# A change to a kernel

A Trainium2 kernel in Tile. Each change is traced through the code before it is run; then its result is given, and at the end why.

## The inputs

From the reference program:

~~~python
D_MODEL = 1024
BATCH = 1
SEQ = 1024
DEPTH = 1
HEAD_DIM = 64
ATTN_WIDTH = D_MODEL // 2
N_ATTN_HEADS = ATTN_WIDTH // HEAD_DIM
N_KV_HEADS = 2
GQA_GROUP = N_ATTN_HEADS // N_KV_HEADS
KV_WIDTH = N_KV_HEADS * HEAD_DIM
N_BRANCH = 3
MLP_WIDTH = D_MODEL - ATTN_WIDTH
MLP_GROUP_DIM = 64
N_MLP_GROUPS = MLP_WIDTH // MLP_GROUP_DIM
MIX_WIDTH = ATTN_WIDTH + MLP_WIDTH
IN_SIZES = (ATTN_WIDTH, KV_WIDTH, KV_WIDTH, KV_WIDTH, KV_WIDTH, KV_WIDTH, KV_WIDTH,
            N_BRANCH * N_ATTN_HEADS, MLP_WIDTH, MLP_WIDTH)
IN_WIDTH = sum(IN_SIZES)
CMP_LEN = 32
CMP_STRIDE = 16
CMP_HIDDEN = 256
SLC_LEN = 64
SLC_TOPK = 16
WINDOW = 512
QBLK = 64
CHUNK = 128
D_FF = -(-8 * D_MODEL // (3 * 256)) * 256
ALPHA = (2.0 * DEPTH) ** 0.25
BETA = (8.0 * DEPTH) ** -0.25
LN_EPS = 1e-5
NEG = -1e30
FORCED_SCORE = 1e6
kernel_name = "hymba_nsa_gmlp_deepnorm_adaln"
_first_inputs = setup_inputs
_narrow_inputs = setup_inputs
~~~

The reference program's inputs, by name, type and shape:

~~~text
x: float32 [1, 1024, 1024]
c: float32 [1, 1024]
w_ada: float32 [1, 1024, 6144]
b_ada: float32 [1, 6144]
w_in: float32 [1, 1024, 2328]
cmp_pos: float32 [1, 2, 32, 64]
cmp_w1: float32 [1, 2, 2048, 256]
cmp_w2: float32 [1, 2, 256, 64]
vn_g: float32 [1, 512]
vn_b: float32 [1, 512]
w_s: float32 [1, 8, 128, 128]
b_s: float32 [1, 8, 128]
out_g: float32 [1, 1024]
w_o: float32 [1, 1024, 1024]
ln1_g: float32 [1, 1024]
ln1_b: float32 [1, 1024]
w1: float32 [1, 1024, 2816]
w3: float32 [1, 1024, 2816]
w2: float32 [1, 2816, 1024]
ln2_g: float32 [1, 1024]
ln2_b: float32 [1, 1024]
~~~

## The kernel

This version passes the check below. Parts that the changes do not touch are left out, as marked.

~~~python
from contextlib import ExitStack
import concourse.bass as bass
import concourse.tile as tile
from concourse import mybir
from concourse.masks import make_identity
from concourse._compat import with_exitstack
F32 = mybir.dt.float32
F32R = mybir.dt.float32r
AF = mybir.ActivationFunctionType
ALU = mybir.AluOpType
AX = mybir.AxisListType.X
PSUM = bass.MemoryType.PSUM
MULT, ADD, SUB = ALU.mult, ALU.add, ALU.subtract
S = 1024
D = 1024
NT = 8
NK = 8
NH = 8
ALPHA = 2.0 ** 0.25
EPS = 1e-5
BIG = 4.0e32
SLOPE = [2.0 ** -(h + 1) for h in range(NH)]
OFF = {"q": 0, "kc": 512, "vc": 640, "ksl": 768, "vsl": 896, "kwn": 1024, "vwn": 1152, "gt": 1280, "u": 1304, "v": 1816}
NOSYNC = mybir.DependencyInfo(mybir.DependencyClass.NoSync, mybir.DependencyReason.DATA)
NB, NR = 41, 4
PMAX, LEAD, TL = 10, 50.0, 2
WO = {(1, 0): 4}
NPT = 6
GR = ((0, 1), (1, 1), (2, 1), (3, 1), (4, 2), (6, 1), (7, 1))
EO, ES = 2, 1
RL = (2, 1, 0)
PU, NVS = (1, (2, 4, 6, 7)), (1, 1, 2, 2, 2, 2, 2, 2)
UA, PK = 6, 3
def f(ap):
    return ap.bitcast(F32)
@with_exitstack
def hymba_kernel(ctx, tc, x, c, w_ada, b_ada, w_in, cmp_pos, cmp_w1, cmp_w2, vn_g, vn_b, w_s, b_s,
# ... lines 38 to 41 left out
    V_, P_, A_ = nc.vector, nc.gpsimd, nc.scalar
    dma = nc.sync.dma_start
    cst = ctx.enter_context(tc.tile_pool(name="cst", bufs=1))
    blk = ctx.enter_context(tc.tile_pool(name="blk", bufs=1))
    sml = ctx.enter_context(tc.tile_pool(name="sml", bufs=2))
    pss = ctx.enter_context(tc.tile_pool(name="pss", bufs=2, space=PSUM))
    psg = ctx.enter_context(tc.tile_pool(name="psg", bufs=4, space=PSUM))
    dram = ctx.enter_context(tc.tile_pool(name="dram", bufs=1, space=bass.MemoryType.DRAM))
    cnt, lasth, lastp, lasts = [0], [], [], []
    marks = []
    def nm_(p):
        cnt[0] += 1
        return f"{p}{cnt[0]}"
    def B(nm="b", dt=F32):
        return blk.tile([128, 1024], dt, tag="b", name=nm_(nm), bufs=NB)
    def RAW(nm="raw"):
        return blk.tile([128, 1024], F32, tag="raw", name=nm_(nm), bufs=NR)
    def H2(dt=F32, tag="h2"):
        return sml.tile([128, 512], dt, tag=tag, name=nm_(tag), bufs=NPT if tag == "pt" else 4)
    def G(nm="g"):
        return psg.tile([128, 512], F32, tag="g", name=nm_(nm), bufs=3)
    def S2(nm="s"):
        return pss.tile([128, 2, 512], F32, tag="s", name=nm_(nm))
    def order(a, b):
        tc.add_manual_dep(a.ins, b.ins.name, NOSYNC, reason="order")
        return a
    def load(o, i, la=4):
        d = dma(o, i)
        if len(marks) >= la:
            order(d, marks[-la])
        return d
    def mm3(o, lh, rh, start, stop, after=None):
        a = nc.tensor.matmul(o, lh[0], rh[0], start=start, stop=False)
        if after is not None:
            order(a, after)
        nc.tensor.matmul(o, lh[0], rh[1], start=False, stop=False)
        r = nc.tensor.matmul(o, lh[1], rh[0], start=False, stop=stop)
        if stop:
            marks.append(r)
    def rnd(e, o, i):
        if e == "A":
            A_.activation(o, i, AF.Copy)
        else:
            V_.tensor_copy(o, i)
    def sub(o, i, h):
        return V_.tensor_tensor(o, i, f(h), SUB)
    def g64(ap):
        return ap.rearrange("p (g d) -> p g d", d=64)
    def bc64(ap, n):
        return ap.unsqueeze(2).to_broadcast([128, n, 64])
    ident = cst.tile([128, 128], F32, name="ident")
    make_identity(nc, ident)
    ones = cst.tile([128, 128], F32, name="ones")
    V_.memset(ones, 1.0)
    mhalf = cst.tile([128, 1], F32, name="mhalf")
    V_.memset(mhalf, -0.5)
    def rstd(o, v, n, scale):
        V_.tensor_scalar(o, v, scale, EPS, MULT, ADD)
        lastp[:] = [P_.tensor_tensor(o, o, mhalf.to_broadcast([128, n]), ALU.pow)]
    def trans4(p, src):
        for j in range(4):
            nc.tensor.transpose(out=p[:, j * 128:(j + 1) * 128], in_=src(j), identity=ident)
    seq = [None]
    def dseq(o, i):
        d = dma(o, i)
        if seq[0] is not None:
            order(d, seq[0])
        seq[0] = d
# ... lines 110 to 114 left out
    ccol = cst.tile([128, 8], F32, name="ccol")
    V_.tensor_copy(ccol, pc[:, 0:8])
    cact = cst.tile([128, 8], F32, name="cact")
    A_.activation(cact, ccol, AF.Tanh, scale=0.5)
# ... lines 119 to 121 left out
    def load_ada(q, n):
        for k4 in range(0, NK, 4 // n):
            t = B("ada")
            tv = t.rearrange("p (k a n) -> p k a n", k=4 // n, a=2)
            for a in range(2):
                dseq(tv[:, :, a, :], w_ada[k4 * 128:(k4 + 4 // n) * 128, a * 1024 + q * 128:a * 1024 + (q + n) * 128]
                     .rearrange("(k p) n -> p k n", p=128))
            for k in range(4 // n):
                adat[q, k4 + k] = t[:, k * 256 * n:(k + 1) * 256 * n]
    def load_x(hf, j):
        xb = B("x")
        dseq(xb.rearrange("p (t n) -> p t n", t=4),
             x[hf * 512:(hf + 1) * 512, j * 256:(j + 1) * 256].rearrange("(t p) n -> p t n", p=128))
        xt.append(xb)
    def split(raw, n=1024):
        h, l = B("wH", F32R)[:, :n], B("wL", F32R)[:, :n]
        rnd("A", h, raw)
        lasts[:] = [sub(l, raw, h)]
        return h, l
    wvr, wkr, wv, wkc, lastw = [], [], [], [], []
    def load_wv(k2):
        wvr.append(B("wvr"))
        dseq(wvr[k2].rearrange("p (k n) -> p k n", k=2),
             w_in[k2 * 256:(k2 + 1) * 256, OFF["v"]:OFF["v"] + 512].rearrange("(k p) n -> p k n", p=128))
    def load_wkc(k2):
        wkr.append(RAW("wkr")[:, 0:512])
        dseq(wkr[k2].rearrange("p (k n) -> p k n", k=2),
             w_in[k2 * 256:(k2 + 1) * 256, OFF["kc"]:OFF["kc"] + 256].rearrange("(k p) n -> p k n", p=128))
    def split_start(q):
        if q % 2 == 0:
            h, l = split(wvr[q // 2])
            for i in range(2):
                wv.append((h[:, i * 512:(i + 1) * 512], l[:, i * 512:(i + 1) * 512]))
            h, l = split(wkr[q // 2], 512)
            lastw.append(lasts[0])
            for i in range(2):
                wkc.append((h[:, i * 256:(i + 1) * 256], l[:, i * 256:(i + 1) * 256]))
# ... lines 159 to 172 left out
    cols = cst.tile([128, 80], F32, name="cols")
# ... lines 174 to 176 left out
    posT = cst.tile([128, 64], F32, name="posT")
    bcol, l1g, l1b, og, bs = cols[:, 0:48], cols[:, 48:56], cols[:, 56:64], cols[:, 64:72], cols[:, 72:80]
    mod = cst.tile([128, 4, 8], F32, name="mod")
    def ada_fma(acc, w, k, k0=0):
        if k == k0:
            return V_.tensor_scalar(acc, w, cact[:, k:k + 1], None, MULT)
        return V_.scalar_tensor_tensor(acc, w, cact[:, k:k + 1], acc, MULT, ADD)
    def ada_cols(acc, m, j0, c0, n):
        r = sml.tile([128, 2, n], F32, name="adr")
# ... lines 186 to 197 left out
    def affine_split(p, sc, sh, h, l, e="V"):
        t = H2()
        A_.activation(h, p, AF.Identity, scale=sc, bias=sh)
        if e == "V":
            A_.activation(t, p, AF.Identity, scale=sc, bias=sh)
        else:
            V_.tensor_scalar(t, p, sc, sh, MULT, ADD)
        if e == "P":
            lasth[:] = [P_.tensor_tensor(l, t, f(h), SUB)]
        else:
            lasth[:] = [sub(l, t, h)]
    hH = [B("hH", F32R) for _ in range(NK)]
    hL = [B("hL", F32R) for _ in range(NK)]
    def make_t(k, hf):
        p = G("pt")
        trans4(p, lambda j: xt[hf * 4 + k // 2][:, j * 256 + k % 2 * 128:j * 256 + (k % 2 + 1) * 128])
        return p
    def make_h(k, hf, p):
        cs = slice(hf * 512, hf * 512 + 512)
        affine_split(p, mod[:, 1, k:k + 1], mod[:, 0, k:k + 1], hH[k][:, cs], hL[k][:, cs], "P" if hf else "V")
    def OT(nm="ot"):
        return psg.tile([128, 512], F32, tag="ot", name=nm_(nm), bufs=1)
    def start_mm(k, hf):
        for t in range(4):
            sl = slice(hf * 512 + t * 128, hf * 512 + (t + 1) * 128)
            mm3(acc4[t // 2][:, t % 2, :], (hH[k][:, sl], hL[k][:, sl]), wv[k], k == 0, k == NK - 1)
        for a in range(2):
            wk = [w[:, a * 128:(a + 1) * 128] for w in wkc[k]]
            cs = slice(hf * 512, hf * 512 + 512)
            mm3(acck[a], wk, (hH[k][:, cs], hL[k][:, cs]), k == 0, k == NK - 1)
    def split_w_ws(src, views, small=False):
        raw = RAW()
        rv = raw.rearrange("p (k n) -> p k n", k=NK)
# ... lines 231 to 256 left out
    def proj_ts(t, w, o):
        sl = slice(t * 128, (t + 1) * 128)
        for k in range(NK):
            mm3(o, (hH[k][:, sl], hL[k][:, sl]), w[k], k == 0, k == NK - 1)
    def proj_ws(w, hf, o):
        cs = slice(hf * 512, hf * 512 + 512)
        for k in range(NK):
            mm3(o, w[k], (hH[k][:, cs], hL[k][:, cs]), k == 0, k == NK - 1)
# ... lines 265 to 298 left out
    def v_gelu(t, o):
        if t % 2 == 0:
            vn[t // 2] = B("vn")
        A_.activation(vn[t // 2][:, (t % 2) * 512:(t % 2) * 512 + 512], o, AF.Gelu_apprx_tanh)
    def norm_v(pairs):
        st = [sml.tile([128, 32], F32, name="st") for _ in pairs]
# ... lines 305 to 324 left out
    def advance(gen, after, n):
        for _ in range(n):
            try:
                gen.send(after)
            except StopIteration:
                return
# ... lines 331 to 354 left out
    def bgstep(n=1):
        for _ in range(n):
            for q in bgs:
                if q:
                    q.pop(0)()
    def lazy(nm):
        c_ = []
        def get():
            if not c_:
                c_.append(B(nm))
            return c_[0]
        return get
    def ada_tiles(src, acc, bias=None):
        def one(k):
            t = RAW("ada")
            for a in range(2):
                load(t[:, a * 512:(a + 1) * 512], src(k, a), 3)
            if k == 0 and bias is not None:
                P_.memset(acc(), 0.0)
                load(acc()[0:1], bias, 3)
                V_.scalar_tensor_tensor(acc(), t, cact[:, 0:1], acc(), MULT, ADD)
            else:
                ada_fma(acc(), t, k)
        for k in range(NK):
            bgs[0].append(lambda k=k: one(k))
        for _ in range(3):
            bgs[0].append(lambda: None)
    rowt = {}
    def ada_row(j, nm):
        acc = lazy("acc")
        ada_tiles(lambda k, a: w_ada[k * 128:(k + 1) * 128, j * 1024 + a * 512:j * 1024 + (a + 1) * 512], acc,
                  b_ada[0:1, j * 1024:(j + 1) * 1024])
        def fin():
            o = rowt[nm] = B(nm)
            for hf in range(2):
                p = G("pr")
                nc.tensor.matmul(p, ones, acc()[:, hf * 512:hf * 512 + 512], start=True, stop=True)
                V_.tensor_scalar(o[:, hf * 512:hf * 512 + 512], p, 1.0, None, ADD)
        bgs[0].append(fin)
    ada_row(2, "g1r")
    for hf in range(2):
        acc_ = lazy("acc")
        ada_tiles(lambda k, a, hf=hf: w_ada[k * 128:(k + 1) * 128, (3 + a) * 1024 + hf * 512:(3 + a) * 1024 + (hf + 1) * 512], acc_)
        bgs[0].append(lambda hf=hf, acc_=acc_: ada_cols(acc_().rearrange("p (a n) -> p a n", a=2), 2, 3, hf * 4, 4))
    A2 = cst.tile([128, 8], F32, name="A2")
    B2 = cst.tile([128, 8], F32, name="B2")
    def fin_ab():
        V_.tensor_tensor(A2, l1g, mod[:, 3, :], MULT)
        V_.tensor_tensor(B2, l1b, mod[:, 3, :], MULT)
        V_.tensor_tensor(B2, B2, mod[:, 2, :], ADD)
    bgs[0].append(fin_ab)
    kcH = cst.tile([128, 2, 64], F32R, name="kcH")
    kcL = cst.tile([128, 2, 64], F32R, name="kcL")
    vcm = [cst.tile([128, 128], F32R, name=f"vcm{i}") for i in range(2)]
    cmps = {}
    def cmp_blk(a, q):
        bb = RAW("blk")
        bv = bb.rearrange("p (l v n) -> p l v n", l=8, v=2)
        V_.memset(bv[:, :, :, 63:64], 0.0)
        for lp in range(2):
            for kv in range(2):
                base = kT[a][kv * 64:kv * 64 + 64, q * 16 + lp:q * 16 + lp + 1]
                iv = bass.AP(tensor=base.tensor, offset=base.offset, ap=[list(base.ap[0]), [2, 8], [16, 63]])
                pv = posT[kv * 64:kv * 64 + 64, a * 32 + q * 16 + lp:a * 32 + q * 16 + lp + 15:2].unsqueeze(2).to_broadcast([64, 8, 63])
                o = bv[lp * 64:lp * 64 + 64, :, kv, 0:63]
                order((V_ if kv or lp else P_).tensor_tensor(o, iv, pv, ADD), marks[-1])
        cmps[a, q] = split(bb)
    def cmp_mm(a, q, l4):
        if q == 0 and l4 == 0:
            cmps[a] = OT("hid")
        raw = RAW()
        r0 = (q * 8 + l4) * 128
        load(raw.rearrange("p (l n) -> p l n", l=4), cmp_w1[0, a, r0:r0 + 512].rearrange("(l p) n -> p l n", p=128))
        wh = split(raw)
        for l in range(4):
            mm3(cmps[a][:, 0:256], [t[:, (l4 + l) * 128:(l4 + l + 1) * 128] for t in cmps[a, q]],
                [t[:, l * 256:(l + 1) * 256] for t in wh], q == 0 and l4 + l == 0, q == 1 and l4 + l == 7)
    def cmp_fin(a):
        cb = B("cb")
        hs, hT = cb[:, 0:256], cb[:, 256:512].rearrange("p (a n) -> p a n", a=2)
        w2a = cb[:, 512:640].rearrange("p (a d) -> p a d", a=2)
        w2d = cb[:, 640:896].rearrange("p (a z d) -> p a z d", a=2, z=2)
        load(w2a, cmp_w2[0, a].rearrange("(i p) d -> p i d", p=128))
        A_.activation(hs, cmps[a][:, 0:256], AF.Gelu_apprx_tanh)
        yield
        p = G("ph")
        for i in range(2):
            nc.tensor.transpose(out=p[:, i * 128:(i + 1) * 128], in_=hs[:, i * 128:(i + 1) * 128], identity=ident)
        V_.tensor_copy(cb[:, 256:512], p[:, 0:256])
        yield
        p = G("pk2")
        if a == 0:
            for i in range(2):
                V_.tensor_copy(w2d[:, :, i, :], w2a)
            for i in range(2):
                nc.tensor.matmul(p[:, 0:128], w2d[:, i].rearrange("p z d -> p (z d)"), hT[:, i, :], start=(i == 0), stop=(i == 1))
            kf = kcH.rearrange("p v n -> p (v n)")
            rnd("A", kf, p[:, 0:128])
            sub(kcL.rearrange("p v n -> p (v n)"), p[:, 0:128], kf)
        else:
            for i in range(2):
                nc.tensor.matmul(p[:, 0:64], hT[:, i, :], w2a[:, i, :], start=(i == 0), stop=(i == 1))
            for kv in range(2):
                src = p[kv * 64:kv * 64 + 64, 0:64]
# ... lines 459 to 464 left out
    def proj_u(t):
        if t % 2 == 0:
            yb = B("ym")
            ymb.append(yb)
            ym.extend([yb[:, 0:512], yb[:, 512:1024]])
        o = G("pu")
        proj_ts(t, wu, o)
        A_.activation(ym[t], o, AF.Gelu_apprx_tanh)
    cmp_blk(0, 0)
    for t in range(PU[0]):
        proj_u(t)
    P_.affine_select(out=wsv, in_=wsv, pattern=[[0, 8], [-1, 128]], compare_op=ALU.is_ge, fill=0.0, base=0, channel_multiplier=1)
    wsT = B("wsT")
    for a in range(2):
# ... lines 479 to 481 left out
    nv = norm_v((0, 1))
    next(nv)
    fins = [cmp_fin(a) for a in range(2)]
    m, pu = 0, PU[0]
    for a in range(2):
        for q in range(2):
            for l4 in (0, 4):
                cmp_mm(a, q, l4)
                advance(nv, lasts[0], NVS[m])
                m += 1
                if l4 == 0 and a * 2 + q < 3:
                    cmp_blk((a * 2 + q + 1) // 2, (q + 1) % 2)
                if m in PU[1]:
                    proj_u(pu)
                    pu += 1
        next(fins[a])
        if a == 1:
            next(fins[0])
    while pu < UA:
        proj_u(pu)
        pu += 1
        for g in fins[1:]:
            next(g, None)
    for g in fins:
        next(g, None)
        next(g, None)
    def gating(t2):
        vv = vn[t2].rearrange("p (n g d) -> p n g d", n=2, d=64)
        for g in range(0, 8, 4):
            o = G("psv")
            for gg in range(4):
                nc.tensor.matmul(o[:, gg * 128:(gg + 1) * 128], wsT[:, (g + gg) * 128:(g + gg + 1) * 128], vv[:, :, g + gg, :],
                                 start=True, stop=True)
            for gg in range(4):
                yv = ymb[t2].rearrange("p (n g d) -> p n g d", n=2, d=64)[:, :, g + gg, :]
                lasth[:] = [V_.scalar_tensor_tensor(yv, o[:, gg * 128:(gg + 1) * 128].rearrange("p (n d) -> p n d", d=64),
                                        bs[:, g + gg:g + gg + 1], yv, ADD, MULT)]
# ... lines 519 to 524 left out
    def rms(y, n):
        st = sml.tile([128, 16], F32, name="st8")[:, 0:n]
        sq = (H2() if n == 8 else B("sq"))[:, 0:n * 64]
        A_.activation(sq, y, AF.Square)
        V_.tensor_reduce(out=st, in_=g64(sq), op=ADD, axis=AX)
        rstd(st, st, n, 1.0 / 64)
        P_.tensor_tensor(g64(y), g64(y), bc64(st, n), MULT)
    def q_weights(pr):
        return split_w_ws(w_in, [(pr * 64, 64, 0), (pr * 64 + 256, 64, 64)], pr % 2 == 1)
    V = []
    gate = cst.tile([128, 8, 24], F32, name="gate")
    for t in range(NT):
# ... lines 537 to 547 left out
        r = sub(vv[:, :, 1, :], ov, vv[:, :, 0, :])
        A_.activation(gate[:, t, :], o[:, 256:280], AF.Tanh, scale=0.5)
        bgstep()
        if t == 0:
            nv = norm_v((2, 3))
            next(nv)
        advance(nv, r, 2)
        if t == 7:
# ... lines 556 to 558 left out
    g0 = gate[:, 0, :].rearrange("p (h b) -> p h b", b=3)[:, :, 0]
    P_.affine_select(out=g0, in_=g0, pattern=[[0, 8]], compare_op=ALU.is_ge, fill=0.0, base=-31, channel_multiplier=1)
    KHb = {(br, hf): B("KH", F32R) for br in range(2) for hf in range(2)}
    KLb = {(br, hf): B("KL", F32R) for br in range(2) for hf in range(2)}
    KH = lambda br, kv, hf: KHb[br, hf][:, kv * 512:(kv + 1) * 512]
    KL = lambda br, kv, hf: KLb[br, hf][:, kv * 512:(kv + 1) * 512]
    for br in range(2):
        if br:
            wq = q_weights(0)
        for hf in range(2):
            o = G("pk")
            proj_ws(wkw if br else wks, hf, o)
            for kv in range(2):
                ps = slice(kv * 64, kv * 64 + 64)
                po = slice(64 - kv * 64, 128 - kv * 64)
                kh = KH(br, kv, hf)
                rnd("A", kh[ps], o[ps])
                sub(KL(br, kv, hf)[ps], o[ps], kh[ps])
                dma(f(kh[po]), f(kh[ps]))
                dma(f(KL(br, kv, hf)[po]), f(KL(br, kv, hf)[ps]))
            bgstep(2)
            if br == 0 and hf == 0:
                gating(3)
            rms(ymb[br * 2 + hf], 16)
    Qb = {(kv, hf, p): B("Q", F32R) for kv in range(2) for hf in range(2) for p in range(2)}
    Q = lambda h, hf: Qb[h // 4, hf, h % 4 // 2][:, (h % 2) * 512:(h % 2) * 512 + 512]
    def q_group(pr, hf):
        o = G("pq")
        proj_ws(wq, hf, o)
        for a in range(2):
            h = pr + 4 * a
            sc = 0.125 / SLOPE[h]
            ps = slice(a * 64, a * 64 + 64)
            po = slice(64 - a * 64, 128 - a * 64)
            qt = Q(h, hf)
            A_.activation(qt[ps], o[ps], AF.Copy, scale=sc)
            V_.scalar_tensor_tensor(qt[po], o[ps], sc, f(qt[ps]), MULT, SUB)
        bgstep(2)
    for pr in range(4):
        wn = q_weights(pr + 1) if pr < 3 else None
        if pr < 3:
            q_group(pr, 0)
# ... lines 601 to 605 left out
    distw, distc = dwc[:, 0:640], dwc[:, 640:760]
    order(P_.iota(distm, pattern=[[1, 1024]], base=-896, channel_multiplier=-1, allow_small_or_imprecise_dtypes=True), marks[-2])
    P_.affine_select(out=distm, in_=distm, pattern=[[-1, 1024]], compare_op=ALU.is_ge, fill=-BIG, base=896, channel_multiplier=1)
    P_.affine_select(out=distw, in_=distm[:, 384:1024], pattern=[[1, 640]], compare_op=ALU.is_ge, fill=-BIG, base=-1,
                     channel_multiplier=-1)
    order(P_.iota(distc, pattern=[[16, 120]], base=31 - 896, channel_multiplier=-1, allow_small_or_imprecise_dtypes=True), marks[-2])
    P_.affine_select(out=distc, in_=distc, pattern=[[-16, 120]], compare_op=ALU.is_ge, fill=-BIG, base=896 - 31, channel_multiplier=1)
    def softmax(P, ps, master, slope, nm, den):
        V_.tensor_tensor_reduce(out=P, in0=ps, in1=master, scale=-slope, scalar=3.0e38, op0=ADD, op1=ALU.min, accum_out=nm)
        A_.activation(P, P, AF.Exp, scale=-1.0, bias=nm, accum_out=den)
    ORDER = list(range(NT - 1, -1, -1))
    ATT = ORDER
    units = [(i, kv, br) for i in ATT for kv in range(2) for br in (0, 2, 1)]
    Y = [None] * NT
    ots, stt, PP = {}, {}, {}
    def span(u):
        i, kv, br = u
        if br == 0:
            return 0, 64
        return (0 if br == 1 else max(0, i - 4) * 128), (i + 1) * 128
    def gcol(i, h, br):
        return gate[:, i, h * 3 + br:h * 3 + br + 1]
    def stage_a(u, hh, pre=False):
        i, kv, br = u
        hf = i // 4
        qs = slice((i % 4) * 128, (i % 4) * 128 + 128)
        lo, hi = span(u)
        if hh == 0:
            stt[u] = sml.tile([128, 3, 4], F32, name="ast", bufs=6)
        st = stt[u]
        ps = S2("ps").rearrange("p a n -> p (a n)")
        if br == 0:
            Pc = PP[u, 0] = sml.tile([128, 4, 64], F32, name="Pc", bufs=2)
            for hh in range(4):
                o = ps[:, hh * 256:hh * 256 + 256]
                ql = Q(kv * 4 + hh, hf)[:, qs]
                nc.tensor.matmul(o, ql, kcH[:, kv:kv + 1, :].to_broadcast([128, 4, 64]), start=True, stop=False)
                nc.tensor.matmul(o, ql, kcL[:, kv:kv + 1, :].to_broadcast([128, 4, 64]), start=False, stop=True)
            for hh in range(4):
                softmax(Pc[:, hh, :], ps[:, hh * 256:hh * 256 + 64], distc[:, 56 - 8 * i:120 - 8 * i], SLOPE[kv * 4 + hh],
                        st[:, 0, hh:hh + 1], st[:, 1, hh:hh + 1])
            V_.reciprocal(st[:, 2, :], st[:, 1, :])
            for hh in range(4):
                P_.tensor_scalar(Pc[:, hh, :], Pc[:, hh, :], st[:, 2, hh:hh + 1], gcol(i, kv * 4 + hh, 0), MULT, MULT)
            return
        h = kv * 4 + hh
        W = hi - lo
        cuts = []
        for kf in range(2):
# ... lines 655 to 657 left out
            if b - a < 256:
                if a == kf * 512:
                    b = a + 256
                else:
                    a = b - 256
            cuts.append((kf, ps[:, a:b], slice(a - kf * 512, b - kf * 512)))
        for kf, o, ks in cuts:
            nc.tensor.matmul(o, Q(h, hf)[:, qs], KH(br - 1, kv, kf)[:, ks], start=True, stop=False)
        for kf, o, ks in cuts:
            nc.tensor.matmul(o, Q(h, hf)[:, qs], KL(br - 1, kv, kf)[:, ks], start=False, stop=True)
        if i >= 4:
            P = (RAW("P") if pre else B("P"))[:, 0:W]
        else:
            if hh % 2 == 0:
                PP[u, "b"] = B("P")
            P = PP[u, "b"][:, (hh % 2) * 512:(hh % 2) * 512 + W]
        PP[u, hh] = P
        m = distm[:, 1024 - W:1024] if br == 1 else distw[:, 640 - W:640]
        softmax(P, ps[:, lo:hi], m, SLOPE[h], st[:, 0, hh:hh + 1], st[:, 1, hh:hh + 1])
        V_.reciprocal(st[:, 2, hh:hh + 1], st[:, 1, hh:hh + 1])
        P_.tensor_scalar(P, P, st[:, 2, hh:hh + 1], gcol(i, h, br), MULT, MULT)
    late_rms = []
    def stage_t(u, j):
# ... lines 681 to 684 left out
        if br == 0:
            for hh in range(4):
                nc.tensor.transpose(out=pt[0:64, hh * 128:(hh + 1) * 128], in_=PP[u, 0][:, hh, :], identity=ident)
            rnd("A", ph[0:64], pt[0:64])
            sub(ph[64:128], pt[0:64], ph[0:64])
            return ph, None
        trans4(pt, lambda hh: PP[u, hh][:, j * 128 - lo:(j + 1) * 128 - lo])
        pl = H2(F32R, "pt")
# ... lines 693 to 695 left out
    def stage_v(u, j, hl):
        i, kv, br = u
        if br == 0:
            ots[i, kv] = OT()
            nc.tensor.matmul(ots[i, kv], vcm[kv], hl[0], start=True, stop=False)
            return
        ot = ots[i, kv]
        vs = V[j][:, ((br - 1) * 2 + kv) * 128:((br - 1) * 2 + kv + 1) * 128]
        last = br == 1 and j == i
        nc.tensor.matmul(ot, vs, hl[0], start=False, stop=False)
        r = nc.tensor.matmul(ot, vs, hl[1], start=False, stop=last)
        if last:
            marks.append(r)
            ots[i, kv] = H2()
            A_.activation(ots[i, kv], ot, AF.Copy)
    def stage_e(i, kv):
        po = G("po")
        trans4(po, lambda hh: ots[i, kv][:, hh * 128:(hh + 1) * 128])
        if Y[i] is None:
            yb = B("y")
            Y[i - i % 2], Y[i - i % 2 + 1] = yb[:, 0:512], yb[:, 512:1024]
        V_.tensor_reduce(out=Y[i][:, kv * 256:kv * 256 + 256].rearrange("p (h d) -> p h d", d=64),
                         in_=po.rearrange("p (h z d) -> p h d z", z=2, d=64), op=ADD, axis=AX)
        if kv == 1 and i in RL:
            late_rms.append(i)
        elif kv == 1:
            rms(Y[i], 8)
    asteps, csteps = [], []
    for n, u in enumerate(units):
        lo, hi = span(u)
        w = 2.0 if u[2] == 0 else (hi - lo) / 128.0
        asteps += [(n, u, hh, w) for hh in range(1 if u[2] == 0 else 4)]
        csteps += [(n, u, j) for j in ([0] if u[2] == 0 else range(lo // 128, hi // 128))]
    na, adone, cdone, live = 5, 10.0, 0.0, 4.0
# ... lines 730 to 735 left out
    def load_wo():
        k = len(wor)
        wor.append(RAW("wor"))
        load(wor[k], w_o[k * 128:(k + 1) * 128], 3)
    def ln_stats(r):
        st6 = sml.tile([128, 2, 6], F32, name="st6")
        mv = sml.tile([128, 4], F32, name="mv")
        for a in range(2):
            V_.bn_stats(st6[:, a, :], r[:, a * 512:a * 512 + 512])
        V_.bn_aggr(mv[:, 0:2], st6)
        rstd(mv[:, 2:3], mv[:, 1:2], 1, 1.0)
        return mv
    def make_y(t):
        yH, yL = B("yH", F32R), B("yL", F32R)
        for a in range(2):
            p = G("py")
            trans4(p, lambda j: (ym[t] if a else Y[t])[:, j * 128:(j + 1) * 128])
            sl = slice(a * 512, a * 512 + 512)
            rnd("A", yH[:, sl], p)
            sub(yL[:, sl], p, yH[:, sl])
        return yH, yL
    Z = [None] * NT
    zspill = dram.tile([NT, 128, 1024], F32, name="zspill")
    X1, BOP = [None] * NK, {n: [None] * 4 for n in ("B11", "B21", "B22", "T1", "T2", "T3", "T4")}
    def halves(t):
        return t[:, 0:512], t[:, 512:1024]
    def spill_z(hf):
        for t in range(hf * 4, hf * 4 + 4):
            dma(zspill[t], Z[t])
    def affine(e, o, p, k):
        if e == "A":
            A_.activation(o, p, AF.Identity, scale=A2[:, k:k + 1], bias=B2[:, k:k + 1])
        else:
            V_.tensor_scalar(o, p, A2[:, k:k + 1], B2[:, k:k + 1], MULT, ADD)
    def make_h2a():
        for k in range(NK):
            if k % 2 == 0:
                bh, bl, bx = B("h2H", F32R), B("h2L", F32R), B("h2X")
            h, l, xx = halves(bh)[k % 2], halves(bl)[k % 2], halves(bx)[k % 2]
            p = OT("pz") if k % 2 else G("pz")
            trans4(p, lambda j: Z[4 + j][:, k * 128:(k + 1) * 128])
# ... lines 777 to 780 left out
            BOP["B21" if k >= 4 else "B11"][k % 4] = (h, l)
            yield
        spill_z(1)
    def make_h2b():
        for i in range(4):
# ... lines 786 to 788 left out
            for k in (i, 4 + i):
# ... lines 790 to 792 left out
                affine("A", xx, p, k)
                xs.append(xx)
                if k >= 4:
                    h, l = halves(bh)[i % 2], halves(bl)[i % 2]
                    affine("A", h, p, k)
                    sub(l, xx, h)
                    BOP["B22"][i] = (h, l)
            ta, tb = B("ta"), B("tb")
            (t1, t3), (t2, t4) = halves(ta), halves(tb)
            V_.tensor_tensor(t1, xs[0], X1[i], SUB)
            V_.tensor_tensor(t3, xs[1], xs[0], SUB)
            V_.tensor_tensor(t2, xs[1], t1, SUB)
            V_.tensor_tensor(t4, X1[4 + i], t2, SUB)
            for t, (n0, n1) in ((tb, ("T2", "T4")), (ta, ("T1", "T3"))):
                h, l = split(t)
                for n, hh, ll in zip((n0, n1), halves(h), halves(l)):
                    BOP[n][i] = (hh, ll)
            yield
        spill_z(0)
    def advance_h2(n=1):
        for _ in range(n):
            if h2gen:
                next(h2gen[0], None)
    def split_wo(k):
        if k >= len(wor):
            load_wo()
        h, l = B("woH", F32R), B("woL", F32R)
        A_.activation(h, wor[k], AF.Copy, scale=og[:, k:k + 1])
        V_.scalar_tensor_tensor(l, wor[k], og[:, k:k + 1], f(h), MULT, SUB)
        wo.append((h, l))
    h2gen = []
    groups = [(ORDER[0:2], [1] * 8)] + [([t], [8]) for t in ORDER[2:6]] + [(ORDER[6:8], [2, 2, 1, 1, 1, 1])]
    def out_proj(ts, chunks, ys, os_):
        k0 = 0
        for kn in chunks:
            for (yH, yL), o in zip(ys, os_):
                for hf in range(2):
                    cs = slice(hf * 512, hf * 512 + 512)
                    for k in range(k0, k0 + kn):
                        ks = slice(k * 128, k * 128 + 128)
                        mm3(o[:, hf, :], (yH[:, ks], yL[:, ks]), (wo[k][0][:, cs], wo[k][1][:, cs]), k == 0, k == NK - 1)
                    if kn > 1:
                        advance_h2()
            k0 += kn
            yield
    os0, early, first = [], None, None
    def start_wo():
        nonlocal first
        ts = groups[0][0]
        split_wo(0)
        ys = [make_y(ts[0])]
        yield
        ys.append(make_y(ts[1]))
        yield
        os0[:] = [S2("pwo") for t in ts]
        first = out_proj(*groups[0], ys, os0)
        for k in range(1, NK):
            split_wo(k)
            next(first)
            yield
    NC_ = len(csteps)
    for n in range(NC_ + TL):
        if n < NC_:
            un, u, j = csteps[n]
            if u[2] == 0 and (u[0], u[1]) in WO:
                for k in range(WO[u[0], u[1]]):
                    load_wo()
            while na < len(asteps):
                an, au, hh, w = asteps[na]
                if an > un and (live >= PMAX or adone - cdone >= LEAD):
                    break
                stage_a(au, hh)
                adone += w
                live += (au[2] != 0) * (1.0 if au[0] >= 4 else 0.5)
                na += 1
            tq.append((u, j, stage_t(u, j)))
        if n >= TL:
            u, j, hl = tq.pop(0)
            stage_v(u, j, hl)
            cdone += 2.0 if u[2] == 0 else 4.0
            if u[2] and (j + 1) * 128 == span(u)[1]:
                live -= 4.0 if u[0] >= 4 else 2.0
                if u[2] == 1:
                    eq.append((n + 2, u[0], u[1]))
        if n >= NC_ - EO and early is None:
            early = start_wo()
        if early and n >= NC_ - EO and (n - NC_ + EO) % ES == 0:
            next(early, None)
        while eq and (n >= eq[0][0] or n == NC_ + TL - 1):
            _, i, kv = eq.pop(0)
            stage_e(i, kv)
    for i in late_rms:
        rms(Y[i], 8)
    ada_row(5, "g2r")
    for _ in early:
        pass
    for n_, (ts, chunks) in enumerate(groups):
        for t in ts:
            Z[t] = B("z")
            load(Z[t], x[t * 128:(t + 1) * 128])
        if n_:
            os_ = [S2("pwo") for t in ts]
# ... lines 895 to 897 left out
        for _ in first:
            pass
        if n_ < len(groups) - 1:
            ynext = [make_y(t) for t in groups[n_ + 1][0]]
        bgstep(4)
        for t, o in zip(ts, os_):
            z = Z[t]
            for a in range(2):
                hs = slice(a * 512, a * 512 + 512)
                v = H2()
                V_.tensor_tensor(v, o[:, a, :], rowt["g1r"][:, hs], MULT)
                V_.scalar_tensor_tensor(z[:, hs], z[:, hs], ALPHA, v, MULT, ADD)
            mv = ln_stats(z)
            V_.tensor_scalar(z, z, mv[:, 0:1], mv[:, 2:3], SUB, MULT)
        if t == 4:
            h2gen.append(make_h2a())
    advance_h2(100)
    h2gen[:] = [make_h2b()]
    NP = 11
    DN = ("P1", "P5", "P2", "P3", "P6", "P7", "P4")
    comb = {(i, p): dram.tile([128, 1024], F32, name=f"comb{i}_{p}") for i in DN for p in range(NP)}
    def put(i, p, side, src):
        dma(comb[i, p][:, side * 512:side * 512 + 512], src)
    def w2_sums(p):
        (b11, b12), (b21, b22) = r = [halves(RAW("w2r")) for _ in range(2)]
        for z in range(2):
            load(r[z][0], w2[(2 * p + z) * 128:(2 * p + z + 1) * 128, 0:512], 8)
            load(r[z][1], w2[(2 * p + z) * 128:(2 * p + z + 1) * 128, 512:1024], 8)
            for a in range(2):
                P_.tensor_tensor(r[z][a], r[z][a], rowt["g2r"][:, a * 512:a * 512 + 512], MULT)
        (t1, t3), (t2, t4) = halves(B("wt")), halves(B("wt"))
        V_.tensor_tensor(t1, b12, b11, SUB)
        V_.tensor_tensor(t3, b22, b12, SUB)
        V_.tensor_tensor(t2, b22, t1, SUB)
        V_.tensor_tensor(t4, b21, t2, SUB)
        for i, b in zip(("P1", "P2", "P3", "P4", "P5", "P6", "P7"), (b11, b21, b22, t4, t1, t2, t3)):
            put(i, p, 1, b)
    ops, silu, keep, acts = {}, {}, {}, {}
    def load_w(src, ff):
        raw = RAW()
        load(raw.rearrange("p (k n) -> p k n", k=NK), src[:, ff * 128:(ff + 1) * 128].rearrange("(k p) n -> p k n", p=128), 8)
        return raw
    def pieces(h, l, o=0):
        return [(h[:, o + i * 128:o + (i + 1) * 128], l[:, o + i * 128:o + (i + 1) * 128]) for i in range(4)]
    raws = {}
    def prep1(p, w):
        r = load_w((w1, w3)[w], 2 * p)
        if (p, w) not in steps[:NE]:
            raws[p, w] = r
        h, l = split(r)
        ops[p, w] = {"A11": pieces(h, l), "A12": pieces(h, l, 512)}
    def prep2(p, w):
        r1, r2 = raws.pop((p, w), None), load_w((w1, w3)[w], 2 * p + 1)
        if r1 is None:
            r1 = load_w((w1, w3)[w], 2 * p)
        (a11, a12), (a21, a22) = halves(r1), halves(r2)
        sa, sb = B("sa"), B("sb")
        (s1, s2), (s3, s4) = halves(sa), halves(sb)
        V_.tensor_tensor(s1, a21, a22, ADD)
        V_.tensor_tensor(s2, s1, a11, SUB)
# ... lines 958 to 964 left out
        w22 = B("w22", F32R)
        h, l = halves(w22)
        rnd("A", h, a22)
        sub(l, a22, h)
        o["A22"] = pieces(h, l)
    def prod(o, a, b, start=True):
        for i in range(4):
            (lh, ll), (rh, rl) = a[i], b[i]
            nc.tensor.matmul(o, lh, rh, start=start and i == 0, stop=False, skip_group_check=not start)
            nc.tensor.matmul(o, lh, rl, start=False, stop=False, skip_group_check=not start)
            r = nc.tensor.matmul(o, ll, rh, start=False, stop=i == 3, skip_group_check=not start)
        marks.append(r)
    def act_out(p, w, q, c):
        if w == 0:
            s = silu[p, q] = H2()
            A_.activation(s, c, AF.Silu)
        else:
            s = silu.pop((p, q))
            V_.tensor_tensor(s, s, c, MULT)
            a = acts.setdefault(p, {})
# ... lines 985 to 987 left out
            if q == 1:
                (s1, s3), (s2, s4) = a["s"] = halves(B("as")), halves(B("as"))
                V_.tensor_tensor(s1, a[1], a[3], ADD)
                V_.tensor_tensor(s3, a[0], a[1], SUB)
                V_.tensor_tensor(s2, s1, a[0], SUB)
                for i, t in (("P5", s1), ("P6", s2), ("P7", s3)):
                    put(i, p, 0, t)
            if q == 2:
# ... lines 996 to 998 left out
    def up_first(p, w):
        o = ops[p, w]
        a = G("pa")
        prod(a, o["A11"], BOP["B11"])
        p1 = keep[p, w] = H2(F32, "pt")
        A_.activation(p1, a, AF.Copy)
        return a
    def up_second(p, w, a):
        prod(a, ops[p, w]["A12"], BOP["B21"], False)
        act_out(p, w, 0, a)
    def up_rest(p, w, a):
        o, p1 = ops[p, w], keep.pop((p, w))
        b = (OT if (2 * p + w) % 2 else G)("pb")
        cd = S2("pcd")
        c, d = cd[:, 0, :], cd[:, 1, :]
        prod(b, o["S2"], BOP["T2"])
        V_.tensor_tensor(p1, p1, b, ADD)
        prod(c, o["S1"], BOP["T1"])
        p5 = H2(F32, "pt")
        A_.activation(p5, c, AF.Copy)
        if a is not None:
            up_second(p, w, a)
        prod(d, o["S3"], BOP["T3"])
        p7 = H2(F32, "pt")
        A_.activation(p7, d, AF.Copy)
        P_.tensor_tensor(p5, p5, p7, ADD)
        prod(c, o["S4"], BOP["B22"], False)
        P_.tensor_tensor(p5, p5, p1, ADD)
        act_out(p, w, 3, p5)
        V_.tensor_tensor(p7, p1, c, ADD)
        act_out(p, w, 1, p7)
        prod(d, o["A22"], BOP["T4"], False)
        V_.tensor_tensor(p1, p1, d, ADD)
        act_out(p, w, 2, p1)
    steps = [(p, w) for p in range(NP) for w in range(2)]
    NE = 4
    for n in range(NE):
        prep1(*steps[n])
    prep2(*steps[0])
    prep2(*steps[1])
    for n in range(NE):
        up_second(*steps[n], up_first(*steps[n]))
        advance_h2()
    advance_h2(100)
    for n, s in enumerate(steps):
        if 1 < n + 1 < len(steps):
            if n + 1 >= NE:
                prep1(*steps[n + 1])
            prep2(*steps[n + 1])
        if s[1] == 0:
            w2_sums(s[0])
        up_rest(*s, up_first(*s) if n >= NE else None)
    R = [B("r") for _ in range(NT)]
    lag, lab = B("lag"), B("lab")
    load(lag, ln1_g[0:1].to_broadcast([128, 1024]))
    P_.tensor_scalar(lag, lag, ALPHA, 0.0, MULT, ADD)
    load(lab, ln1_b[0:1].to_broadcast([128, 1024]))
    P_.tensor_scalar(lab, lab, ALPHA, 0.0, MULT, ADD)
    for t in (4, 5, 6, 7, 0, 1, 2, 3):
        load(R[t], zspill[t])
        P_.tensor_tensor(R[t], R[t], lag, MULT)
        P_.tensor_tensor(R[t], R[t], lab, ADD)
    l2 = []
    def norm_out(t, on_dve):
        st6 = sml.tile([128, 2, 6], F32, name="st6")
        mv = sml.tile([128, 4], F32, name="mv")
        for a, h in enumerate(halves(R[t])):
            V_.bn_stats(st6[:, a, :], h)
        V_.bn_aggr(mv[:, 0:2], st6)
        rstd(mv[:, 2:3], mv[:, 1:2], 1, 1.0)
        z = B("zo")
        if not on_dve:
            P_.tensor_scalar(mv[:, 3:4], mv[:, 0:1], mv[:, 2:3], -1.0, MULT, MULT)
            A_.activation(z, R[t], AF.Identity, scale=mv[:, 2:3], bias=mv[:, 3:4])
            V_.tensor_tensor(z, z, l2[0], MULT)
            P_.tensor_tensor(z, z, l2[1], ADD)
            dma(out[t * 128:(t + 1) * 128], z)
            return
        hs = [slice(a * 512, a * 512 + 512) for a in range(2)]
        for h in hs:
            V_.scalar_tensor_tensor(z[:, h], R[t][:, h], mv[:, 0:1], l2[0][:, h], SUB, MULT)
        for h in hs:
            V_.scalar_tensor_tensor(z[:, h], z[:, h], mv[:, 2:3], l2[1][:, h], MULT, ADD)
            dma(out[t * 128:(t + 1) * 128, h], z[:, h])
    seq2 = [(i, p) for i in DN for p in range(NP)]
    ops2 = {}
    def prep_down(n):
        if n < len(seq2):
            raw = RAW("cr")
            dma(raw, comb[seq2[n]])
            ops2[seq2[n]] = split(raw)
    def down(i, p, t, o, cont):
        h, l = ops2[i, p]
        ts_ = slice(t * 128, t * 128 + 128)
        for n, (x_, y_) in enumerate(((h, h), (h, l), (l, h))):
            r = nc.tensor.matmul(o, x_[:, ts_], y_[:, 512:1024], start=not cont and p == 0 and n == 0, stop=p == NP - 1 and n == 2,
                                 skip_group_check=cont)
        if p == NP - 1:
            marks.append(r)
    def add(e, o, a, b):
        e.tensor_tensor(o, a, b, ADD)
    def small():
        return [h for _ in range(2) for h in halves(B("sn"))]
    bX = bY = None
    LA2, LAST = 4, 6
    for n in range(LA2):
        prep_down(n)
    for n, (i, p) in enumerate(seq2):
        prep_down(n + LA2)
        if p == 0:
            cont = i in ("P2", "P3", "P4")
            if i in ("P1", "P6"):
                bX = [s2[:, a, :] for s2 in (S2("px"), S2("px")) for a in range(2)]
            elif i in ("P5", "P7"):
                bY = [G("py2"), G("py2"), G("py2"), OT("py2")]
            o = bX if i in ("P1", "P2", "P6") else bY
        if i == "P4" and p >= NP - LAST:
            continue
        for t in range(4):
            down(i, p, t, o[t], cont)
        if p < NP - 1:
            continue
        if i in ("P1", "P5"):
            sn = small()
            if i == "P1":
                p1s = sn
            else:
                p5s = sn
            for t in range(4):
                A_.activation(sn[t], o[t], AF.Copy)
        for t in range(4):
            (c11, c12), (c21, c22) = halves(R[4 + t]), halves(R[t])
            if i == "P2":
                add(V_, c11, c11, o[t])
            elif i == "P3":
                add(V_, c12, c12, o[t])
            elif i == "P6":
                add(V_, p1s[t], p1s[t], o[t])
                add(V_, c12, c12, p1s[t])
            elif i == "P7":
                add(V_, c22, c22, o[t])
        if i == "P3":
            for v in (ln2_g, ln2_b):
                l2.append(B("l2"))
                load(l2[-1], v[0:1].to_broadcast([128, 1024]))
        if i == "P6":
            for t in range(4):
                norm_out(4 + t, False)
            for t in range(4):
                c21, c22 = halves(R[t])
                add(P_, p5s[t], p5s[t], p1s[t])
                add(P_, c22, c22, p5s[t])
                add(P_, c21, c21, p1s[t])
    for t in range(4):
        for p in range(NP - LAST, NP):
            down("P4", p, t, o[t], True)
        c21 = halves(R[t])[0]
        add(V_, c21, c21, o[t])
        norm_out(t, t >= 2)
_INS = ["x", "c", "w_ada", "b_ada", "w_in", "cmp_pos", "cmp_w1", "cmp_w2", "vn_g", "vn_b", "w_s", "b_s",
        "out_g", "w_o", "ln1_g", "ln1_b", "w1", "w3", "w2", "ln2_g", "ln2_b"]
def kernel(**inputs):
    import numpy as _np
    import concourse.bacc as _bacc
    from concourse.bass_utils import run_bass_kernel_spmd as _run
    nc = _bacc.Bacc("TRN2", target_bir_lowering=False, num_devices=1)
    arrays, args = {}, []
    for name in _INS:
        a = _np.ascontiguousarray(inputs[name])
        arrays[f"in_{name}"] = a
        args.append(nc.dram_tensor(f"in_{name}", a.shape, mybir.dt.from_np(a.dtype), kind="ExternalInput").ap())
    o = nc.dram_tensor("out_0", (1, S, D), F32, kind="ExternalOutput").ap()
    with tile.TileContext(nc, schedule_with_timeline_sim=True) as tc:
        hymba_kernel(tc, *args, o)
    r = _run(nc, [arrays], core_ids=[0])
    return r.results[0]["out_0"]
~~~

## The check

Each version is built for the chip and then run in the instruction-level simulator with its race detector on. The run must end, and the outputs must be finite and agree with the reference within bounds. A version can fail by a data race, a semaphore race, a deadlock, NaN or inf, wrong values, a read of memory that it has not written, or a refusal by the build. The simulator fills memory that was never written with NaN and refuses most reads of bytes that still belong to an earlier tile. Tile gives a tile its slot at its first write; tiles of one tag take their slots in the order in which the code first writes them, while other ready work may be reordered; a deadlock over slots is found when the kernel is built. The race detector takes semaphore waits and drains, with what follows from them, as order. Queue order serves between TensorE's matmuls and transposes, except in the row-tile case below; on another engine it does not order a compute instruction's write after an earlier compute instruction's read, whatever the distance. It also counts as data races, when nothing orders them, two engines on one PSUM bank and 32-partition quadrant, reads included; two matmuls from different row tiles of one tiling mode into one bank and quadrant; and two Pool instructions in which different Q7 cores both read or both write the same 16 partitions, the cores being counted from each operand's start partition. A wait on an engine's compute instruction covers its earlier compute instructions. Most reads of SBUF or PSUM bytes last written under another tensor's name are refused, padding included.

## Change 1, to the kernel above

~~~diff
--- before.py
+++ after.py
@@ -1054,30 +1054,51 @@
     P_.tensor_scalar(lag, lag, ALPHA, 0.0, MULT, ADD)
     load(lab, ln1_b[0:1].to_broadcast([128, 1024]))
     P_.tensor_scalar(lab, lab, ALPHA, 0.0, MULT, ADD)
-    for t in (4, 5, 6, 7, 0, 1, 2, 3):
-        load(R[t], zspill[t])
-        P_.tensor_tensor(R[t], R[t], lag, MULT)
-        P_.tensor_tensor(R[t], R[t], lab, ADD)
     l2 = []
-    def norm_out(t, on_dve):
-        st6 = sml.tile([128, 2, 6], F32, name="st6")
-        mv = sml.tile([128, 4], F32, name="mv")
-        for a, h in enumerate(halves(R[t])):
-            V_.bn_stats(st6[:, a, :], h)
-        V_.bn_aggr(mv[:, 0:2], st6)
-        rstd(mv[:, 2:3], mv[:, 1:2], 1, 1.0)
+    HS = [slice(a * 512, a * 512 + 512) for a in range(2)]
+    lastm = [None]
+    def at(ins):
+        return order(ins, lastm[0]) if lastm[0] is not None else ins
+    def add(o, b):
+        at(V_.tensor_tensor(o, o, b, ADD))
+    rows_in = [4, 5, 6, 7, 0, 1, 2, 3]
+    def row_in():
+        if rows_in:
+            t = rows_in.pop(0)
+            dma(R[t], zspill[t])
+    def residual(t):
+        row_in()
+        at(V_.tensor_tensor(R[t], R[t], lag, MULT))
+        yield
+        add(R[t], lab)
+        yield
+    def stats(t, a, st={}):
+        if t not in st:
+            st[t] = sml.tile([128, 2, 6], F32, name="st6"), sml.tile([128, 4], F32, name="mv")
+        st6, mv = st[t]
+        at(V_.bn_stats(st6[:, a, :], R[t][:, HS[a]]))
+        if a == 0:
+            V_.bn_aggr(mv[:, 0:2], st6)
+            rstd(mv[:, 2:3], mv[:, 1:2], 1, 1.0)
+        return mv
+    def norm_slow(t):
+        mv = stats(t, 0)
+        yield
+        P_.tensor_scalar(mv[:, 3:4], mv[:, 0:1], mv[:, 2:3], -1.0, MULT, MULT)
         z = B("zo")
-        if not on_dve:
-            P_.tensor_scalar(mv[:, 3:4], mv[:, 0:1], mv[:, 2:3], -1.0, MULT, MULT)
-            A_.activation(z, R[t], AF.Identity, scale=mv[:, 2:3], bias=mv[:, 3:4])
-            V_.tensor_tensor(z, z, l2[0], MULT)
-            P_.tensor_tensor(z, z, l2[1], ADD)
-            dma(out[t * 128:(t + 1) * 128], z)
-            return
-        hs = [slice(a * 512, a * 512 + 512) for a in range(2)]
-        for h in hs:
+        at(A_.activation(z, R[t], AF.Identity, scale=mv[:, 2:3], bias=mv[:, 3:4]))
+        yield
+        at(V_.tensor_tensor(z, z, l2[0], MULT))
+        yield
+        at(P_.tensor_tensor(z, z, l2[1], ADD))
+        dma(out[t * 128:(t + 1) * 128], z)
+        yield
+    def norm_fast(t):
+        mv = stats(t, 0)
+        z = B("zo")
+        for h in HS[::-1]:
             V_.scalar_tensor_tensor(z[:, h], R[t][:, h], mv[:, 0:1], l2[0][:, h], SUB, MULT)
-        for h in hs:
+        for h in HS[::-1]:
             V_.scalar_tensor_tensor(z[:, h], z[:, h], mv[:, 2:3], l2[1][:, h], MULT, ADD)
             dma(out[t * 128:(t + 1) * 128, h], z[:, h])
     seq2 = [(i, p) for i in DN for p in range(NP)]
@@ -1091,18 +1112,32 @@
         h, l = ops2[i, p]
         ts_ = slice(t * 128, t * 128 + 128)
         for n, (x_, y_) in enumerate(((h, h), (h, l), (l, h))):
-            r = nc.tensor.matmul(o, x_[:, ts_], y_[:, 512:1024], start=not cont and p == 0 and n == 0, stop=p == NP - 1 and n == 2,
-                                 skip_group_check=cont)
-        if p == NP - 1:
-            marks.append(r)
-    def add(e, o, a, b):
-        e.tensor_tensor(o, a, b, ADD)
+            lastm[0] = nc.tensor.matmul(o, x_[:, ts_], y_[:, 512:1024], start=not cont and p == 0 and n == 0,
+                                        stop=p == NP - 1 and n == 2, skip_group_check=cont)
     def small():
         return [h for _ in range(2) for h in halves(B("sn"))]
+    todo = []
+    def later(*fs):
+        for f_ in fs:
+            todo.append(f_() if callable(f_) else f_)
+    def step():
+        while todo:
+            try:
+                next(todo[0])
+                return
+            except StopIteration:
+                todo.pop(0)
+    def one(o, b):
+        add(o, b)
+        yield
     bX = bY = None
     LA2, LAST = 4, 6
     for n in range(LA2):
         prep_down(n)
+    row_in()
+    row_in()
+    for t in range(4):
+        later(residual(4 + t))
     for n, (i, p) in enumerate(seq2):
         prep_down(n + LA2)
         if p == 0:
@@ -1113,48 +1148,63 @@
                 bY = [G("py2"), G("py2"), G("py2"), OT("py2")]
             o = bX if i in ("P1", "P2", "P6") else bY
         if i == "P4" and p >= NP - LAST:
+            step()
             continue
         for t in range(4):
             down(i, p, t, o[t], cont)
+        step()
         if p < NP - 1:
             continue
         if i in ("P1", "P5"):
             sn = small()
+            for t in range(4):
+                A_.activation(sn[t], o[t], AF.Copy)
             if i == "P1":
                 p1s = sn
+                for t in range(4):
+                    later(residual(t), one(R[t][:, HS[0]], sn[t]), one(R[t][:, HS[1]], sn[t]), one(R[4 + t][:, HS[1]], sn[t]))
             else:
-                p5s = sn
-            for t in range(4):
-                A_.activation(sn[t], o[t], AF.Copy)
+                for t in range(4):
+                    later(one(R[t][:, HS[1]], sn[t]))
         for t in range(4):
             (c11, c12), (c21, c22) = halves(R[4 + t]), halves(R[t])
             if i == "P2":
-                add(V_, c11, c11, o[t])
+                add(c11, o[t])
             elif i == "P3":
-                add(V_, c12, c12, o[t])
-            elif i == "P6":
-                add(V_, p1s[t], p1s[t], o[t])
-                add(V_, c12, c12, p1s[t])
+                add(c12, o[t])
             elif i == "P7":
-                add(V_, c22, c22, o[t])
+                add(c22, o[t])
         if i == "P3":
             for v in (ln2_g, ln2_b):
                 l2.append(B("l2"))
                 load(l2[-1], v[0:1].to_broadcast([128, 1024]))
         if i == "P6":
+            while todo:
+                step()
+            def end1(t, o=o):
+                add(R[4 + t][:, HS[1]], o[t])
+                stats(4 + t, 1)
+                yield
             for t in range(4):
-                norm_out(4 + t, False)
+                add(R[t][:, HS[1]], o[t])
             for t in range(4):
-                c21, c22 = halves(R[t])
-                add(P_, p5s[t], p5s[t], p1s[t])
-                add(P_, c22, c22, p5s[t])
-                add(P_, c21, c21, p1s[t])
+                later(end1(t), norm_slow(4 + t))
+            for t in range(4):
+                later(one(R[t][:, HS[0]], o[t]))
+        if i == "P7":
+            for t in range(4):
+                stats(t, 1)
+    while todo:
+        step()
     for t in range(4):
         for p in range(NP - LAST, NP):
             down("P4", p, t, o[t], True)
-        c21 = halves(R[t])[0]
-        add(V_, c21, c21, o[t])
-        norm_out(t, t >= 2)
+        add(R[t][:, HS[0]], o[t])
+        if t < 2:
+            for _ in norm_slow(t):
+                pass
+        else:
+            norm_fast(t)
 _INS = ["x", "c", "w_ada", "b_ada", "w_in", "cmp_pos", "cmp_w1", "cmp_w2", "vn_g", "vn_b", "w_s", "b_s",
         "out_g", "w_o", "ln1_g", "ln1_b", "w1", "w3", "w2", "ln2_g", "ln2_b"]
 def kernel(**inputs):
~~~

### Trace

1. The diff, hunk by hunk.
- Hunk 1: the Pool residual loop becomes the generator `residual` on VectorE, with `row_in` loading `R[t]` from `zspill`. `norm_out` splits into `stats` (tags `st6`, `mv`, bufs 2 in `sml`), `norm_slow` and `norm_fast`. `at` adds a NoSync edge to `lastm[0]`, the last matmul traced.
- Hunk 2: `down` records `lastm` and no longer appends to `marks`. It adds the queue `todo`, `later`, `step`, `one`, two early `row_in()` calls and four queued residuals.
- Hunk 3: one `step()` per trip. The P1, P5 and P6 sums go into `R` separately. After P6, reads of `bX` (tag `s`, bufs 2) are deferred. `stats(t, 1)` follows P7. A flush precedes the tail.

2. Loads of `R`. `rows_in` = 4,5,6,7,0,1,2,3. Two calls load 4 and 5. `residual(4)` loads 6, (5) loads 7, (6) loads 0, (7) loads 1, `residual(0)` loads 2 and `residual(1)` loads 3. Each later row is loaded two residuals before its own use, so no read precedes its DMA.

3. Queue count, with n = 11·phase + p and DN = P1, P5, P2, P3, P6, P7, P4.
- `step` executes one yield; an exhausted generator is popped within the same call.
- Residuals 4..7 take 8 steps, n = 0..7. Steps at n = 8..10 find nothing.
- After n = 10, 4·(2+3) = 20 items are queued. After n = 21 (P5), 4 more follow. The 24 items run at n = 11..34.
- Direct adds: `c11` at n = 32, `c12` at n = 43, both after residual(4+t). For `R[t]`, t<4, `residual(t)` precedes its `one` items in the queue, and the P5 items come later still. Every multiply by `lag` is traced before any addend.

4. Arithmetic. PSUM continues with `cont`: P2's bank holds P1+P2, P3's holds P5+P3, P4's holds P7+P4.
- c11: the P2 bank, unchanged.
- c12, before: P3 bank + (P1+P6). After: `one(R[4 + t][:, HS[1]], sn[t])` gives P1, `end1` gives P6, and P3 is direct.
- c22, before: P7 + P5 + P1 + P6. After: P1 item, P5 item, the direct P6 add, the P7 add.
- c21, before: P1 + P6 + P4 bank. After: P1 item, deferred `one(R[t][:, HS[0]], o[t])`, tail add.
All four sums match. `end1(t, o=o)` binds `bX` at definition, and `one(..., o[t])` evaluates its argument at the call; both are P6's banks.

5. Deferred reads of `bX`. P7 and P4 write `bY` only, and `S2` is not called after P6, so those two tiles keep P6's values. P7's read of `bY` is traced at n = 65, before P4 accumulates at n = 66. The deferred PSUM reads are all VectorE with one PSUM input each, which is legal.

6. Schedule after P6 (n = 54). Each t queues `end1` (1 yield) and `norm_slow` (4 yields): 20 items, then 4 `one`: 24 items. Steps at n = 55..65 run 11 of them: end1(0), four of norm_slow(4), end1(1), four of norm_slow(5), and end1(2) at n = 65. Steps at n = 66..76 run the next 11, and the flush runs the last 2.

7. Is the `st` cache sound? `st={}` is created with the `def`, once per trace. `stats(t, 1)` writes `st6[:, 1, :]`; `stats(t, 0)` writes `st6[:, 0, :]` and then runs `bn_aggr`. Every row calls a=1 first. The halves are final at each call: c12 after `end1`'s add, c22 after the P7 add, c21 after the tail add.

8. Slots of tag `st6`. The call is `sml.tile([128, 2, 6], F32, name="st6")` with no `bufs`, and the pool is `tc.tile_pool(name="sml", bufs=2)`. The file sets `bufs=6` explicitly on `name="ast"`, which shows that tiles of one name share slots. The old `norm_out` wrote and aggregated each `st6` in one run, so two slots rotated freely. First writes now come in this order:
- row 4 (n = 55), released after `bn_aggr` at n = 56; row 5 (n = 60), released at n = 61.
- row 6 at n = 65 (end1(2)), taking a slot.
- still at n = 65, `if i == "P7": for t in range(4): stats(t, 1)` writes rows 0, 1, 2, 3. Row 0 takes the second slot. Row 1 takes row 6's slot once norm_slow(6)'s `bn_aggr` runs; that chain has an edge to a P4 matmul of n = 66, which needs only P7's adds, so it can complete.
- row 2 needs a slot while rows 0 and 1 hold both.

9. Can row 0's `st6` be released? It needs `stats(0, 0)`, which reads `R[0][:, HS[0]]` after the deferred `one` and the tail add. By data alone these do not need row 2's statistics. Tile may reorder ready work, so the question is whether an edge ties them back.
- `one(R[0][:, HS[0]], o[0])` reads `bX[0]`, final since P6, with an edge to the last P4 matmul of n = 70.
- The tail matmuls `down("P4", p, 0, ...)`, p = 5..10, read `ops2` from `split`. At n = 61..72, `prep_down(n + 4)` covers indices up to 76.
- Tag `b` is first written in code order. The `zo` of norm_slow(6) is a `B("zo")` tile traced among these splits.

10. Following row 7. end1(3) runs at n = 70: items 12..15 are norm_slow(6) at n = 66..69, and item 16 is end1(3). Its `st6` is first written after those of rows 0..3 in code order, so it waits behind rows 2 and 3. norm_slow(7) runs at n = 71..74, and its `zo` is first written at n = 72, after `prep_down(76)` in that trip. All split tiles precede zo(7), so the tail matmuls are not blocked by it.

11. The tail for row 0 then gives: add, `stats(0, 0)`, `bn_aggr(mv[:, 0:2], st6)`. This needs an `mv` slot, and `mv` tiles are first written in code order: 4, 5, 6, 7, 0, 1, 2, 3. So mv(0) cannot be written before mv(7). The cycle closes:
- mv(7) needs `bn_aggr` of st6(7);
- st6(7) waits behind st6(2) for a slot;
- st6(2) needs st6(0) or st6(1) released;
- those releases need `bn_aggr` into mv(0) or mv(1), which wait behind mv(7).
No reordering breaks this, since each link is a data dependency, a slot count or a same-tag first-write order.

12. Remaining places. Removing `marks.append(r)` only changes which matmul `load` orders the `l2` DMAs after, a NoSync hint. `at` edges point to earlier-traced matmuls. `norm_fast` reverses the half order with the same writes. Pressure on tag `b` changes little, and its total cannot be formed from the printed lines.

13. Weighing. Values, load order and PSUM reads close in steps 2 to 7. The slot cycle of steps 8 to 11 over `st6` and `mv` holds on every schedule and is met while the kernel is built, before any simulation. The forecast is a deadlock.

Verdict before the run: it deadlocks (chance of passing: 6 in 100).

### Result

The version deadlocked.

~~~text
DeadlockException: Deadlock detected!
Tile st6_11263 (needed by I-11265, InstBNStats from kernel.py::1079) is waiting for a slot of tag 'st6' (without tag= or offset=, a tile's tag is its name) of pool 'sml' (bufs=2); all of that tag's slots are held by st6_11257, st6_11260.
If the tiles on a line above must be live at the same time, raise bufs= for their tag or give some of them another tag.
  line 1221, in kernel: with tile.TileContext(nc, schedule_with_timeline_sim=True) as tc:
~~~

## Trying a fix

Steps 8 and 9 found it: `st6_11263`, `I-11265`, is row 2 in the P7 loop; `st6_11257` and `st6_11260` are rows 0 and 1, whose `stats(t, 0)` comes only in the tail. One free `h2` tile can hold every row's statistics without more SBUF.

~~~diff
--- before.py
+++ after.py
@@ -1073,13 +1073,12 @@
         add(R[t], lab)
         yield
-    def stats(t, a, st={}):
-        if t not in st:
-            st[t] = sml.tile([128, 2, 6], F32, name="st6"), sml.tile([128, 4], F32, name="mv")
-        st6, mv = st[t]
-        at(V_.bn_stats(st6[:, a, :], R[t][:, HS[a]]))
+    st6all = H2()[:, 0:96].rearrange("p (t a s) -> p t a s", t=8, a=2)
+    def stats(t, a):
+        at(V_.bn_stats(st6all[:, t, a, :], R[t][:, HS[a]]))
         if a == 0:
-            V_.bn_aggr(mv[:, 0:2], st6)
+            mv = sml.tile([128, 4], F32, name="mv")
+            V_.bn_aggr(mv[:, 0:2], st6all[:, t, :, :])
             rstd(mv[:, 2:3], mv[:, 1:2], 1, 1.0)
-        return mv
+            return mv
     def norm_slow(t):
         mv = stats(t, 0)
~~~

Each row gets twelve columns of its own in one tile, so no statistics wait for another row's release. The printed `h2` users end with the feed-forward part, and no SBUF is added. `mv` is now made beside its aggregate; its two slots rotate through rows 4, 5, 6, 7, 0, 1, 2, 3, each released without a later row. The remaining risks are the sliced view in `bn_aggr` and a fault in the deferred adds that the build error hid. Chance of passing: 85 in 100.

The patched version passed the check.

The pass confirms that the statistics' storage was the fault and that the `bn_aggr` view and the deferred adds hold in the simulator; the patched version was not run on a chip. The patch cures the fault for the check. No part of the change and no printed overlap is given up, and `mv` keeps two slots. Making `mv` beside its `bn_aggr` was not tested alone, so that it was needed is not proven.

## Why change 1 failed

The rule that decides the case is the check's: tiles of one tag are first written in the order in which the code writes them. By the message, a tile without `tag=` or `offset=` takes its name as its tag, so all `st6` tiles share the two slots of `sml`.

Before the change, `norm_out` wrote both halves of an `st6` and aggregated them in one call, so no slot waited on a later tile.

On a chip. The build stops while the instructions are being ordered, so no program exists and nothing reaches a chip.

The trace in hindsight. The forecast was right. Step 8 found the reported fault, row 2 waiting on rows 0 and 1, and step 11 closed the cycle through `mv`; the message names only the `st6` link. The queue counts of steps 3, 6 and 10 recompute. Step 8 inferred slot sharing by name from `bufs=6` on `name="ast"`; the message confirms it. The patched version changes only the statistics storage and where `mv` is made, and it passes. That supports steps 2 to 6 and, of step 7, the order of the calls and that the halves are final, and shows that tag `b`, whose total step 12 left open, does not block the build. The trace named no second fault, and the run showed none.

To carry over. When a change moves a tile's last use far from its first write, as splitting its writes over two distant calls does here, count how many tiles of that tag are live at once against its `bufs`. Then check whether their release needs a tile that comes later in some tag's first-write order.
